# A change to a kernel

A Trainium2 kernel in Tile. Each change is traced through the code before it is run; then its result is given, and at the end why.

## The inputs

From the reference program:

~~~python
D_MODEL = 1024
BATCH = 1
SEQ = 512
DEPTH = 2
N_MIXERS = 4
EXPAND = 2
D_INNER = EXPAND * D_MODEL
EPS = 1e-6
SSD_HEAD_DIM = 64
SSD_HEADS = D_INNER // SSD_HEAD_DIM
SSD_GROUPS = 8
SSD_HPG = SSD_HEADS // SSD_GROUPS
SSD_STATE = 128
SSD_CONV = 5
SSD_CHUNK = 128
SSD_CONV_DIM = D_INNER + 2 * SSD_GROUPS * SSD_STATE
SSD_PROJ = D_INNER + SSD_CONV_DIM + 2 * SSD_HEADS
GLA_HEADS = 4
GLA_DK = D_MODEL // 2 // GLA_HEADS
GLA_DV = D_INNER // GLA_HEADS
GLA_RANK = 16
GLA_NORMALIZER = 16.0
GLA_CHUNK = 64
GLA_QK = GLA_HEADS * GLA_DK
GLA_PROJ = 2 * GLA_QK + 2 * D_INNER + 2 * GLA_RANK
HY_ORDER = 2
HY_SHORT = 3
HY_EMB = 33
HY_BANDS = (HY_EMB - 1) // 2
HY_FFN = 64
HY_INNER = 2
HY_FAST_PCT = 0.3
HY_SLOW_PCT = 1.5
HY_TARGET = 1e-2
HY_PROJ = (HY_ORDER + 2) * D_INNER
HY_FILT = 2 * HY_ORDER * D_INNER
ML_HEADS = 4
ML_DH = D_INNER // ML_HEADS
ML_DK = ML_DH // 2
ML_CONV = 5
ML_CHUNK = 64
ML_PROJ = 3 * D_INNER + 4 * ML_HEADS
~~~

The reference program's inputs, by name, type and shape:

~~~text
x: float32 [1, 512, 1024]
ssd_norm: float32 [1, 1024]
ssd_w_in: float32 [1, 1024, 6208]
ssd_conv_w: float32 [1, 5, 4096]
ssd_conv_b: float32 [1, 4096]
ssd_dt_bias: float32 [1, 2, 32]
ssd_a_log: float32 [1, 2, 32]
ssd_d: float32 [1, 32]
ssd_gnorm: float32 [1, 2048]
ssd_w_out: float32 [1, 2048, 1024]
gla_norm: float32 [1, 1024]
gla_w_in: float32 [1, 1024, 5152]
gla_w_gate: float32 [1, 2, 16, 512]
gla_b_gate: float32 [1, 2, 512]
gla_onorm: float32 [1, 512]
gla_w_out: float32 [1, 2048, 1024]
hy_norm: float32 [0, 1024]
hy_w_in: float32 [0, 1024, 8192]
hy_conv_w: float32 [0, 3, 6144]
hy_conv_b: float32 [0, 6144]
hy_ffn_w_in: float32 [0, 33, 64]
hy_ffn_b_in: float32 [0, 64]
hy_ffn_w_hid: float32 [0, 2, 64, 64]
hy_ffn_b_hid: float32 [0, 2, 64]
hy_ffn_freq: float32 [0, 3, 64]
hy_ffn_w_out: float32 [0, 64, 8192]
hy_d: float32 [0, 2, 2048]
hy_w_out: float32 [0, 2048, 1024]
ml_norm: float32 [0, 1024]
ml_w_in: float32 [0, 1024, 6160]
ml_conv_w: float32 [0, 5, 2048]
ml_conv_b: float32 [0, 2048]
ml_w_q: float32 [0, 4, 512, 256]
ml_w_k: float32 [0, 4, 512, 256]
ml_w_v: float32 [0, 4, 512, 512]
ml_gate_b: float32 [0, 2, 2, 4]
ml_skip: float32 [0, 4, 512]
ml_onorm: float32 [0, 512]
ml_w_out: float32 [0, 2048, 1024]
final_norm: float32 [1024]
~~~

## The kernel

This version passes the check below.

~~~python
from contextlib import ExitStack
import numpy as np
import concourse.bacc as bacc
import concourse.bass as bass
import concourse.tile as tile
from concourse import bass_utils, mybir
from concourse.masks import make_identity
F32 = mybir.dt.float32
F32R = mybir.dt.float32r
U8 = mybir.dt.uint8
AF = mybir.ActivationFunctionType
ALU = mybir.AluOpType
P = 128
L = 512
NT = 4
D = 1024
KD = 8
DI = 2048
EPS = 1e-6
G = 8
X0 = 2048
B0 = 4096
C0 = 5120
DT0 = 6144
GH = 4
GQ0 = 0
GK0 = 512
GV0 = 1024
GZ0 = 3072
GL0 = 5120
RAW_BUFS = 3
SPL_BUFS = 3
LOOK_RAW = 2
LOOK_SPL = 2
class Weights:
    def __init__(self, nc, pool):
        self.nc, self.pool = nc, pool
        self.specs = []
        self.raw = {}
        self.spl = {}
        self.pos = 0
        self.n_raw = 0
        self.n_spl = 0
    def add(self, src, shape, scale=None, pad=None):
        self.specs.append((src, shape, scale, pad))
    def _load(self, i):
        src, (a, b), scale, pad = self.specs[i]
        raw = self.pool.tile([P, 1024], F32, tag="wraw", name=f"wraw{i}", bufs=RAW_BUFS)
        v = raw[:, : a * b].rearrange("p (a b) -> p a b", a=a)
        if pad is None:
            self.nc.sync.dma_start(v, src)
        else:
            self.nc.gpsimd.memset(raw[:, : a * b], 0.0)
            for dst0, s in zip(pad, src):
                self.nc.sync.dma_start(v[:, :, dst0 : dst0 + s.shape[-1]], s)
        self.raw[i] = v
    def _split(self, i):
        nc = self.nc
        _, (a, b), scale, _ = self.specs[i]
        raw = self.raw.pop(i)
        hi = self.pool.tile([P, 1024], F32R, tag="whi", name=f"whi{i}", bufs=SPL_BUFS)
        lo = self.pool.tile([P, 1024], F32R, tag="wlo", name=f"wlo{i}", bufs=SPL_BUFS)
        vh = hi[:, : a * b].rearrange("p (a b) -> p a b", a=a)
        vl = lo[:, : a * b].rearrange("p (a b) -> p a b", a=a)
        if scale is None:
            nc.scalar.copy(vh, raw)
            nc.vector.tensor_tensor(out=vl, in0=raw, in1=vh.bitcast(F32), op=ALU.subtract)
        else:
            for j in range(a):
                g = scale[:, j : j + 1]
                nc.scalar.mul(vh[:, j], raw[:, j], g)
                nc.vector.scalar_tensor_tensor(
                    out=vl[:, j], in0=raw[:, j], scalar=g, in1=vh[:, j].bitcast(F32), op0=ALU.mult, op1=ALU.subtract
                )
        self.spl[i] = (vh, vl)
    def load_ahead(self):
        while self.n_raw < len(self.specs) and self.n_raw <= self.pos + LOOK_RAW:
            self._load(self.n_raw)
            self.n_raw += 1
    def next(self):
        n = len(self.specs)
        while self.n_spl < n and self.n_spl <= self.pos + LOOK_SPL:
            while self.n_raw <= self.n_spl:
                self._load(self.n_raw)
                self.n_raw += 1
            self._split(self.n_spl)
            self.n_spl += 1
        self.load_ahead()
        i = self.pos
        self.pos += 1
        return self.spl.pop(i)
def build(tc, I, out, dbg=None):
    nc = tc.nc
    ctx = ExitStack()
    dbg = dbg or {}
    def dump(name, ap):
        if name in dbg:
            nc.sync.dma_start(dbg[name], ap)
    with ctx:
        cp = ctx.enter_context(tc.tile_pool(name="cp", bufs=1))
        dr = ctx.enter_context(tc.tile_pool(name="dr", bufs=1, space=bass.MemoryType.DRAM))
        ps = ctx.enter_context(tc.tile_pool(name="ps", bufs=1, space=bass.MemoryType.PSUM))
        W = Weights(nc, cp)
        setup = ExitStack()
        ip = setup.enter_context(tc.tile_pool(name="ip", bufs=1))
        def mmb(name):
            return ps.tile([P, 512], F32, tag="mm", name=name, bufs=4)
        def wkb(name):
            return ps.tile([P, 512], F32, tag="wk", name=name, bufs=3)
        def cbb(name):
            return ps.tile([P, 512], F32, tag="cb", name=name, bufs=1)
        def mm3(pt, a, b, first, last):
            nc.tensor.matmul(pt, lhsT=a[0], rhs=b[0], start=first, stop=False)
            nc.tensor.matmul(pt, lhsT=a[0], rhs=b[1], start=False, stop=False)
            nc.tensor.matmul(pt, lhsT=a[1], rhs=b[0], start=False, stop=last)
        def split(hi, lo, src):
            nc.scalar.copy(hi, src)
            nc.vector.tensor_tensor(out=lo, in0=src, in1=hi.bitcast(F32), op=ALU.subtract)
        w_in1, w_out1 = I["ssd_w_in"][0], I["ssd_w_out"][0]
        w_in2, w_out2 = I["gla_w_in"][0], I["gla_w_out"][0]
        h = [cp.tile([P, D], F32, name=f"h{t}") for t in range(NT)]
        nrow = ip.tile([1, D], F32, name="nrow")
        nc.scalar.dma_start(nrow, I["ssd_norm"])
        for t in range(NT):
            nc.sync.dma_start(h[t], I["x"][0, t * P : (t + 1) * P, :])
        nbc2 = cp.tile([P, D], F32, name="nbc2")
        dsk = cp.tile([P, 32], F32, name="dsk")
        stA = ip.tile([P, P], F32, name="stA")
        stB = ip.tile([94, P], F32, name="stB")
        nc.gpsimd.memset(stB, 0.0)
        def small_loads():
            cw = I["ssd_conv_w"][0].rearrange("j (a b) -> j a b", b=P)
            nc.sync.dma_start(stB[92:93, 0:64], I["ssd_dt_bias"].rearrange("o d h -> o (d h)"))
            nc.sync.dma_start(stB[93:94, 0:64], I["ssd_a_log"].rearrange("o d h -> o (d h)"))
            nc.sync.dma_start(stB[0:32], cw[4])
            nc.sync.dma_start(stB[32:64], I["ssd_conv_b"][0].rearrange("(a b) -> a b", b=P))
            nc.sync.dma_start(stB[64:80], I["ssd_gnorm"][0].rearrange("(a b) -> a b", b=P))
            nc.sync.dma_start(stB[80:84], I["gla_onorm"][0].rearrange("(a b) -> a b", b=P))
            nc.sync.dma_start(stB[84:92], I["gla_b_gate"][0].rearrange("d (a b) -> (d a) b", b=P))
            nc.sync.dma_start(stA, cw[0:4].rearrange("j a b -> (j a) b"))
        idn = cp.tile([P, P], F32, name="idn")
        make_identity(nc, idn)
        one = cp.tile([P, P], F32, name="one")
        nc.vector.memset(one, 1.0)
        nhalf = cp.tile([P, 1], F32, name="nhalf")
        nc.vector.memset(nhalf, -0.5)
        ge = cp.tile([P, P], F32, name="ge")
        nc.gpsimd.affine_select(
            out=ge, in_=one, pattern=[[1, P]], compare_op=ALU.is_ge, fill=0.0, base=0, channel_multiplier=-1
        )
        rmf = cp.tile([P, L], F32, name="rmf")
        nc.vector.memset(rmf, 1.0)
        rmb = cp.tile([P, L], F32, name="rmb")
        nc.vector.memset(rmb, 1.0)
        nc.vector.memset(rmf.rearrange("p (c l) -> p c l", l=P)[:, :, 0:1], 0.0)
        nc.vector.memset(rmb.rearrange("p (c l) -> p c l", l=P)[:, :, P - 1 : P], 0.0)
        colA = cp.tile([P, P], F32, name="colA")
        colB = cp.tile([P, 94], F32, name="colB")
        def columns():
            pt = wkb("ptc")
            nc.tensor.transpose(pt[:, 0:94], stB, idn[0:94, 0:94])
            nc.tensor.transpose(pt[:, P : 2 * P], stA, idn)
            nc.scalar.mul(colB[:, 0:64], pt[:, 0:64], 0.5)
            nc.scalar.copy(colB[:, 64:94], pt[:, 64:94])
            nc.scalar.mul(colA, pt[:, P : 2 * P], 0.5)
        gnT, onT, bgT = colB[:, 64:80], colB[:, 80:84], colB[:, 84:92]
        dtbias, alog = colB[0:64, 92:93], colB[0:64, 93:94]
        def cwt(j, a):
            return colA[:, j * 32 + a : j * 32 + a + 1] if j < 4 else colB[:, a : a + 1]
        def cbias(a):
            return colB[:, 32 + a : 33 + a]
        def chan(w, c0, n=P):
            W.add(w[:, c0 : c0 + n].rearrange("(k p) f -> p k f", p=P), (KD, n))
        def tokm(w, c0):
            for kk in range(4):
                W.add(w[kk * 256 : (kk + 1) * 256, c0 : c0 + 512].rearrange("(k p) f -> p k f", p=P), (2, 512))
        def outw(w, r0, scale):
            for hf in range(2):
                for kk in range(2):
                    W.add(
                        w[r0 + kk * 256 : r0 + (kk + 1) * 256, hf * 512 : (hf + 1) * 512].rearrange(
                            "(k p) f -> p k f", p=P
                        ),
                        (2, 512),
                        scale=scale[:, kk * 2 : kk * 2 + 2],
                    )
        for g in range(G):
            if g % 2 == 0:
                tokm(w_in1, (g // 2) * 512)
            if g == 0:
                chan(w_in1, DT0, 64)
            chan(w_in1, B0 + g * P)
            chan(w_in1, C0 + g * P)
            chan(w_in1, X0 + g * 256)
            chan(w_in1, X0 + g * 256 + P)
            if g in (3, 5):
                outw(w_out1, (g // 2 - 1) * 512, gnT[:, 2 * (g - 3) : 2 * (g - 3) + 4])
        outw(w_out1, 2 * 512, gnT[:, 8:12])
        outw(w_out1, 3 * 512, gnT[:, 12:16])
        tokm(w_in2, GV0)
        W.add(
            [w_in2[:, GL0 + 16 * d : GL0 + 16 * (d + 1)].rearrange("(k p) f -> p k f", p=P) for d in range(2)],
            (KD, 64),
            pad=(0, 32),
        )
        for hd in range(GH):
            chan(w_in2, GQ0 + hd * P)
            chan(w_in2, GK0 + hd * P)
            if hd:
                outw(w_out2, (hd - 1) * 512, onT)
            tokm(w_in2, GZ0 + hd * 512)
            if hd + 1 < GH:
                tokm(w_in2, GV0 + (hd + 1) * 512)
        outw(w_out2, 3 * 512, onT)
        uh = cp.tile([P, KD, L], F32R, name="uh")
        ul = cp.tile([P, KD, L], F32R, name="ul")
        def rms(dst, ss, mul, add):
            nc.gpsimd.tensor_scalar(out=dst, in0=ss, scalar1=mul, scalar2=add, op0=ALU.mult, op1=ALU.add)
            nc.gpsimd.tensor_tensor(out=dst, in0=dst, in1=nhalf, op=ALU.pow)
        def norm_T(t, nb, xn):
            sa, sb, sc, rs = (cp.tile([P, 1], F32, tag=f"n{i}", name=f"n{i}", bufs=2) for i in range(4))
            hv = [h[t][:, i * 512 : (i + 1) * 512] for i in range(2)]
            xv = [xn[:, i * 512 : (i + 1) * 512] for i in range(2)]
            nc.scalar.activation(xv[0], hv[0], AF.Square, accum_out=sa)
            nc.gpsimd.tensor_scalar(out=sc, in0=sa, scalar1=1.0 / D, scalar2=EPS, op0=ALU.mult, op1=ALU.add)
            nc.scalar.activation(xv[1], hv[1], AF.Square, accum_out=sb)
            nc.gpsimd.tensor_scalar(out=rs, in0=sb, scalar1=1.0 / D, scalar2=sc, op0=ALU.mult, op1=ALU.add)
            nc.gpsimd.tensor_tensor(out=rs, in0=rs, in1=nhalf, op=ALU.pow)
            for hf in range(2):
                nc.vector.scalar_tensor_tensor(
                    out=xv[hf], in0=hv[hf], scalar=rs, in1=nb[hf], op0=ALU.mult, op1=ALU.mult
                )
                pt = wkb("ptn")
                for k in range(4):
                    nc.tensor.transpose(pt[:, k * P : (k + 1) * P], xv[hf][:, k * P : (k + 1) * P], idn)
                v = pt.rearrange("p (k l) -> p k l", k=4)
                sl = (slice(None), slice(hf * 4, hf * 4 + 4), slice(t * P, (t + 1) * P))
                split(uh[sl], ul[sl], v)
        def proj_ch(m=P):
            wh, wl = W.next()
            pt = mmb("pch")
            for k in range(KD):
                mm3(pt[0:m], (wh[:, k], wl[:, k]), (uh[:, k], ul[:, k]), k == 0, k == KD - 1)
            return pt
        def proj_tok(step=lambda: None):
            pts = [mmb(f"ptk{t}") for t in range(NT)]
            for kk in range(4):
                if kk:
                    step()
                wh, wl = W.next()
                for t in range(NT):
                    sl = slice(t * P, (t + 1) * P)
                    for j in range(2):
                        k = 2 * kk + j
                        mm3(pts[t], (uh[:, k, sl], ul[:, k, sl]), (wh[:, j], wl[:, j]), k == 0, k == KD - 1)
            return pts
        def proj_out(yts, step=lambda: None, done=lambda t, hf: None):
            for hf in range(2):
                pts = [mmb(f"po{t}") for t in range(NT)]
                for kk in range(2):
                    if hf or kk:
                        step()
                    wh, wl = W.next()
                    for t in range(NT):
                        for j in range(2):
                            k = 2 * kk + j
                            mm3(pts[t], yts(k, t), (wh[:, j], wl[:, j]), k == 0, k == 3)
                for t in range(NT):
                    hs = h[t][:, hf * 512 : (hf + 1) * 512]
                    nc.vector.tensor_tensor(out=hs, in0=hs, in1=pts[t], op=ALU.add)
                    done(t, hf)
        nbp = [mmb(f"nb{i}") for i in range(2)]
        for i in range(2):
            nc.tensor.matmul(
                nbp[i], lhsT=one[0:1], rhs=nrow[:, i * 512 : (i + 1) * 512], start=True, stop=True
            )
        W.load_ahead()
        for t in range(NT):
            norm_T(t, [b for b in nbp], ip.tile([P, D], F32, tag="xn", name=f"xn{t}", bufs=2))
        small_loads()
        nc.gpsimd.dma_start(dsk, I["ssd_d"][0].partition_broadcast(P))
        nc.gpsimd.dma_start(nbc2, I["gla_norm"][0].partition_broadcast(P))
        columns()
        dump("uh", uh.bitcast(F32))
        setup.close()
        with tc.tile_pool(name="sp", bufs=1, reuse_waits="tile") as sp:
            TM = {}
            def dt_part():
                pt = proj_ch(64)[0:64]
                def tl(n):
                    return sp.tile([64, L], F32, tag=n, name="d" + n, bufs=4 if n == "xw" else 2)
                v, e, s, q, r = (tl(n) for n in ("th", "et", "wt", "t2", "xw"))
                nc.scalar.activation(v, pt, AF.Identity, bias=dtbias)
                nc.scalar.activation(e, v, AF.Abs)
                nc.scalar.activation(e, e, AF.Exp, scale=-1.0)
                nc.vector.tensor_scalar(out=s, in0=e, scalar1=2.0, scalar2=None, op0=ALU.add)
                nc.vector.reciprocal(s, s)
                nc.vector.tensor_tensor(out=s, in0=s, in1=e, op=ALU.mult)
                nc.vector.tensor_tensor(out=q, in0=s, in1=s, op=ALU.mult)
                nc.vector.tensor_scalar(
                    out=r, in0=q, scalar1=2.0 / 13, scalar2=2.0 / 11, op0=ALU.mult, op1=ALU.add
                )
                nc.vector.tensor_tensor(out=r, in0=r, in1=q, op=ALU.mult)
                for c in (9, 7, 5, 3):
                    nc.vector.scalar_tensor_tensor(
                        out=r, in0=r, scalar=2.0 / c, in1=q, op0=ALU.add, op1=ALU.mult
                    )
                nc.vector.scalar_tensor_tensor(out=r, in0=r, scalar=2.0, in1=s, op0=ALU.add, op1=ALU.mult)
                nc.vector.scalar_tensor_tensor(out=v, in0=v, scalar=0.0, in1=r, op0=ALU.max, op1=ALU.add)
                ea = sp.tile([64, 1], F32, name="ea")
                nc.scalar.activation(ea, alog, AF.Exp)
                la = e
                nc.vector.tensor_scalar(out=la, in0=v, scalar1=ea, scalar2=-1.0, op0=ALU.mult, op1=ALU.mult)
                cum = q
                nc.vector.tensor_tensor_scan(
                    out=cum[0:32], data0=rmf[0:32], data1=la[0:32], initial=0.0, op0=ALU.mult, op1=ALU.add
                )
                nc.vector.tensor_tensor_scan(
                    out=cum[32:64, ::-1], data0=rmb[32:64, ::-1], data1=la[32:64, ::-1], initial=0.0,
                    op0=ALU.mult, op1=ALU.add,
                )
                cumd = dr.tile([G, 4, 8, P], F32, name="cumd")
                for cc in range(4):
                    for d in range(2):
                        nc.gpsimd.dma_start(
                            cumd[:, cc, 4 * d : 4 * d + 4], cum[32 * d : 32 * d + 32, cc * P : (cc + 1) * P]
                        )
                TM["cumd"] = cumd
                pt = wkb("ptd")
                pv = pt.rearrange("p (c k r) -> p c k r", c=4, k=2)
                for c in range(4):
                    nc.tensor.transpose(pv[:, c, 0], v[:, c * P : (c + 1) * P], idn[0:64, 0:64])
                    nc.tensor.transpose(pv[:, c, 1], cum[:, c * P : (c + 1) * P], idn[0:64, 0:64])
                dc = sp.tile([P, 4, 2, 64], F32, name="dc")
                nc.scalar.copy(dc, pv)
                dump("dt", v)
                dump("cum", cum)
                tot = sp.tile([64, 4], F32, name="tot")
                nc.vector.tensor_copy(tot[0:32], cum[0:32].rearrange("p (c l) -> p c l", l=P)[:, :, P - 1])
                nc.vector.tensor_copy(tot[32:64], cum[32:64].rearrange("p (c l) -> p c l", l=P)[:, :, 0])
                rr = sp.tile([64, 4, 64], F32, tag="y", name="rr", bufs=3)
                nc.vector.tensor_tensor(
                    out=rr,
                    in0=idn[0:64, 0:64].unsqueeze(1).to_broadcast([64, 4, 64]),
                    in1=tot.unsqueeze(2).to_broadcast([64, 4, 64]),
                    op=ALU.mult,
                )
                pt = wkb("ptt")
                nc.tensor.matmul(pt[:, 0:256], lhsT=one[0:64], rhs=rr.rearrange("p a b -> p (a b)"), start=True, stop=True)
                totb = sp.tile([P, 4, 64], F32, tag="y", name="totb", bufs=3)
                nc.scalar.copy(totb, pt[:, 0:256].rearrange("p (a b) -> p a b", a=4))
                dt, cu = dc[:, :, 0], dc[:, :, 1]
                diff = sp.tile([P, 4, 32], F32, name="diff")
                nc.vector.tensor_tensor(out=diff, in0=cu[:, :, 32:64], in1=cu[:, :, 0:32], op=ALU.subtract)
                ncb = sp.tile([P, 4, 32], F32, name="ncb")
                nc.vector.tensor_scalar(out=ncb, in0=cu[:, :, 32:64], scalar1=-1.0, scalar2=None, op0=ALU.mult)
                dlt = sp.tile([P, 4, 32], F32, name="dlt")
                nc.vector.tensor_tensor(out=dlt, in0=dt[:, :, 0:32], in1=dt[:, :, 32:64], op=ALU.subtract)
                ex = sp.tile([P, 4, 64], F32, name="ex")
                nc.scalar.activation(ex, cu, AF.Exp)
                ww = sp.tile([P, 4, 64], F32, name="ww")
                nc.vector.tensor_tensor(out=ww, in0=totb, in1=cu, op=ALU.subtract)
                nc.scalar.activation(ww, ww, AF.Exp)
                nc.vector.tensor_tensor(out=ww, in0=ww, in1=dt, op=ALU.mult)
                dec = sp.tile([P, 3, 2, 32], F32, name="dec")
                for j in (1, 2):
                    nc.scalar.activation(dec[:, j, 0], totb[:, j, 0:32], AF.Exp)
                    nc.scalar.activation(dec[:, j, 1], totb[:, 3 - j, 32:64], AF.Exp)
                TM.update(dt=dt, diff=diff, ncb=ncb, dlt=dlt, ex=ex, ww=ww, dec=dec)
            def conv_silu(pt, a, tag):
                cv = sp.tile([P, L], F32, tag=tag, name=f"cv{a}", bufs=2)
                th = sp.tile([P, L], F32, tag="th", name=f"th{a}", bufs=2)
                nc.scalar.activation(cv, pt, AF.Identity, bias=cbias(a), scale=cwt(2, a))
                for j in (1, 3, 0, 4):
                    s = j - 2
                    o0, o1 = max(0, -s), L - max(0, s)
                    nc.vector.scalar_tensor_tensor(
                        out=cv[:, o0:o1], in0=pt[:, o0 + s : o1 + s], scalar=cwt(j, a), in1=cv[:, o0:o1],
                        op0=ALU.mult, op1=ALU.add,
                    )
                nc.scalar.activation(th, cv, AF.Tanh)
                nc.vector.scalar_tensor_tensor(out=cv, in0=th, scalar=1.0, in1=cv, op0=ALU.add, op1=ALU.mult)
                return cv
            def proj_group(g, step):
                b = conv_silu(proj_ch(), 16 + g, "bch")
                step()
                c = conv_silu(proj_ch(), 24 + g, "cch")
                step()
                x0 = conv_silu(proj_ch(), 2 * g, "xch")
                step()
                x1 = conv_silu(proj_ch(), 2 * g + 1, "xch")
                dump(f"b{g}", b)
                dump(f"x{g}", x0)
                return b, c, x0, x1
            def z_gate(pts, pool, n):
                zs = []
                for t in range(NT):
                    z = pool.tile([P, 512], F32, tag="zs", name=f"zs{t}", bufs=n)
                    nc.scalar.activation(z, pts[t], AF.Tanh, scale=0.5)
                    nc.vector.scalar_tensor_tensor(
                        out=z, in0=z, scalar=1.0, in1=pts[t], op0=ALU.add, op1=ALU.mult
                    )
                    zs.append(z)
                return zs
            yT = {}
            def scan_group(g, bcx, zs):
                b, c, x0, x1 = bcx
                hs = slice(4 * g, 4 * g + 4)
                ex, ww, dec = TM["ex"], TM["ww"], TM["dec"]
                csl = [slice(cc * P, (cc + 1) * P) for cc in range(4)]
                def flat(t, d):
                    return t[:, d].rearrange("p a b -> p (a b)")
                bcs = {}
                def load_bc(cc):
                    bct = sp.tile([P, 2, 4, P], F32, tag="bct", name="bct", bufs=2)
                    nc.gpsimd.dma_start(
                        bct.rearrange("p d r l -> p (d r l)"),
                        TM["cumd"][g, cc].rearrange("a l -> (a l)").partition_broadcast(P),
                    )
                    bcs[cc] = bct
                load_bc(0)
                load_bc(1)
                xt = sp.tile([P, 4, 256], F32, tag="xt", name=f"xt{g}", bufs=2)
                for half in range(2):
                    pt = wkb("ptx")
                    for q in range(2):
                        for f, xx in enumerate((x0, x1)):
                            cc = half * 2 + q
                            nc.tensor.transpose(pt[:, q * 256 + f * P : q * 256 + (f + 1) * P], xx[:, csl[cc]], idn)
                    nc.scalar.copy(xt[:, 2 * half : 2 * half + 2], pt.rearrange("p (a b) -> p a b", a=2))
                bt = sp.tile([P, 4, P], F32, tag="bt", name=f"bt{g}", bufs=2)
                pt = wkb("ptb")
                for cc in range(4):
                    nc.tensor.transpose(pt[:, csl[cc]], b[:, csl[cc]], idn)
                nc.scalar.copy(bt, pt.rearrange("p (a b) -> p a b", a=4))
                cb = cbb("cb")
                for cc in range(4):
                    nc.tensor.matmul(cb[:, csl[cc]], lhsT=b[:, csl[cc]], rhs=c[:, csl[cc]], start=True, stop=True)
                yield
                dg = sp.tile([P, 4], F32, tag="dg", name="dg", bufs=2)
                jk = sp.tile([P, P], F32, tag="jk", name="jk", bufs=2)
                for cc in range(4):
                    nc.vector.scalar_tensor_tensor(
                        out=jk, in0=cb[:, csl[cc]], scalar=1.0, in1=idn, op0=ALU.mult, op1=ALU.mult,
                        accum_out=dg[:, cc : cc + 1],
                    )
                coef = sp.tile([P, 4, 4], F32, tag="coef", name="coef", bufs=2)
                nc.vector.tensor_tensor(
                    out=coef, in0=TM["dt"][:, :, 32 + 4 * g : 36 + 4 * g],
                    in1=dg.unsqueeze(2).to_broadcast([P, 4, 4]), op=ALU.mult,
                )
                nc.vector.tensor_tensor(
                    out=coef, in0=coef, in1=dsk[:, hs].unsqueeze(1).to_broadcast([P, 4, 4]), op=ALU.add
                )
                yh = sp.tile([P, 2, L], F32R, tag="yh", name=f"yh{g}", bufs=3)
                yl = sp.tile([P, 2, L], F32R, tag="yl", name=f"yl{g}", bufs=3)
                yT[g] = (yh, yl)
                ms, ys, S, xw = {}, {}, [], {}
                def wx(cc):
                    t = sp.tile([P, 2, 4, 64], F32, tag="xw", name=f"xw{cc}", bufs=4)
                    lo, hi = (0 if cc < 3 else 1), (2 if cc > 0 else 1)
                    wv = ww[:, cc].rearrange("p (d r) -> p d r", d=2)[:, lo:hi, hs]
                    n = hi - lo
                    nc.vector.tensor_tensor(
                        out=t[:, lo:hi],
                        in0=xt[:, cc].rearrange("p (r q) -> p r q", r=4).unsqueeze(1).to_broadcast([P, n, 4, 64]),
                        in1=wv.unsqueeze(3).to_broadcast([P, n, 4, 64]),
                        op=ALU.mult,
                    )
                    xw[cc] = t
                def states():
                    for j in range(3):
                        if j < 2:
                            wx(j)
                            wx(3 - j)
                        pt = wkb("pts")
                        nc.tensor.matmul(pt[:, 0:256], lhsT=bt[:, j], rhs=flat(xw[j], 0), start=True, stop=True)
                        nc.tensor.matmul(
                            pt[:, 256:512], lhsT=bt[:, 3 - j], rhs=flat(xw[3 - j], 1), start=True, stop=True
                        )
                        s = sp.tile([P, 2, 4, 64], F32, tag="st", name=f"st{j}", bufs=4)
                        pv = pt.rearrange("p (d r q) -> p d r q", d=2, r=4)
                        if j == 0:
                            nc.scalar.copy(s, pv)
                        else:
                            nc.vector.tensor_tensor(
                                out=s, in0=S[-1], in1=dec[:, j, :, hs].unsqueeze(3).to_broadcast([P, 2, 4, 64]),
                                op=ALU.mult,
                            )
                            nc.vector.tensor_tensor(out=s, in0=s, in1=pv, op=ALU.add)
                        S.append(s)
                def weights(cc):
                    bct = bcs.pop(cc)
                    et = sp.tile([P, 4, P], F32, tag="et", name="et", bufs=2)
                    wt = sp.tile([P, 4, P], F32, tag="wt", name="wt", bufs=2)
                    for r in range(4):
                        hh = 4 * g + r
                        nc.vector.scalar_tensor_tensor(
                            out=et[:, r], in0=bct[:, 0, r], scalar=TM["diff"][:, cc, hh : hh + 1], in1=bct[:, 1, r],
                            op0=ALU.add, op1=ALU.min,
                        )
                        nc.scalar.activation(et[:, r], et[:, r], AF.Exp, bias=TM["ncb"][:, cc, hh : hh + 1])
                        nc.scalar.activation(
                            wt[:, r], ge, AF.Identity, scale=TM["dlt"][:, cc, hh : hh + 1],
                            bias=TM["dt"][:, cc, 32 + hh : 33 + hh],
                        )
                    nc.vector.tensor_tensor(out=et, in0=et, in1=wt, op=ALU.mult)
                    nc.vector.tensor_tensor(
                        out=et, in0=et, in1=cb[:, csl[cc]].unsqueeze(1).to_broadcast([P, 4, P]), op=ALU.mult
                    )
                    ms[cc] = et
                    if cc < 2:
                        load_bc(cc + 2)
                def outputs(cc):
                    sl, et = csl[cc], ms.pop(cc)
                    pi = wkb("pti")
                    lo, hi = (0 if cc > 0 else 1), (2 if cc < 3 else 1)
                    if lo == 0:
                        nc.tensor.matmul(pi[:, 0:256], lhsT=c[:, sl], rhs=flat(S[cc - 1], 0), start=True, stop=True)
                    if hi == 2:
                        nc.tensor.matmul(pi[:, 256:512], lhsT=c[:, sl], rhs=flat(S[2 - cc], 1), start=True, stop=True)
                    n = hi - lo
                    t2 = sp.tile([P, 2, 4, 64], F32, tag="t2", name="t2", bufs=2)
                    ev = ex[:, cc].rearrange("p (d r) -> p d r", d=2)[:, lo:hi, hs]
                    nc.vector.tensor_tensor(
                        out=t2[:, lo:hi],
                        in0=pi.rearrange("p (d r q) -> p d r q", d=2, r=4)[:, lo:hi],
                        in1=ev.unsqueeze(3).to_broadcast([P, n, 4, 64]),
                        op=ALU.mult,
                    )
                    xc = sp.tile([P, 256], F32, tag="xc", name="xc", bufs=2)
                    for r in range(4):
                        q = slice(r * 64, (r + 1) * 64)
                        nc.scalar.mul(xc[:, q], xt[:, cc, q], coef[:, cc, r : r + 1])
                    py = wkb("pyi")
                    for r in range(4):
                        nc.tensor.matmul(
                            py[:, r * 64 : (r + 1) * 64], lhsT=et[:, r], rhs=xt[:, cc, r * 64 : (r + 1) * 64],
                            start=True, stop=True,
                        )
                    y = sp.tile([P, 256], F32, tag="y", name="y", bufs=3)
                    for i, d in enumerate(range(lo, hi)):
                        nc.vector.tensor_tensor(out=y, in0=xc if i == 0 else y, in1=flat(t2, d), op=ALU.add)
                    nc.vector.tensor_tensor(out=y, in0=y, in1=py[:, 0:256], op=ALU.add)
                    gz = zs[cc][:, (g % 2) * 256 : (g % 2 + 1) * 256]
                    nc.vector.tensor_tensor(out=y, in0=y, in1=gz, op=ALU.mult)
                    ss = sp.tile([P, 1], F32, tag="ss", name="ss", bufs=3)
                    rs = sp.tile([P, 1], F32, tag="rs", name="rs", bufs=3)
                    nc.scalar.activation(xc, y, AF.Square, scale=1.0 / 16, accum_out=ss)
                    rms(rs, ss, 1.0, 4 * EPS)
                    nc.scalar.mul(y, y, rs)
                    ys[cc] = y
                def transposed(half):
                    pt = wkb("pty")
                    for q in range(2):
                        y = ys.pop(2 * half + q)
                        for f in range(2):
                            nc.tensor.transpose(
                                pt[:, (f * 2 + q) * P : (f * 2 + q + 1) * P], y[:, f * P : (f + 1) * P], idn
                            )
                    ls = slice(half * 256, (half + 1) * 256)
                    split(yh[:, :, ls], yl[:, :, ls], pt.rearrange("p (f l) -> p f l", f=2))
                weights(0)
                yield
                states()
                yield
                weights(1)
                yield
                outputs(0)
                yield
                weights(2)
                yield
                outputs(1)
                yield
                weights(3)
                yield
                transposed(0)
                outputs(2)
                yield
                outputs(3)
                yield
                transposed(1)
            def yts1(pr):
                def f(k, t):
                    yh, yl = yT[2 * pr + k // 2]
                    sl = slice(t * P, (t + 1) * P)
                    return yh[:, k % 2, sl], yl[:, k % 2, sl]
                return f
            zs = {}
            grp = {}
            for g in range(G + 1):
                it = iter(scan_group(g - 1, grp.pop(g - 1), zs[(g - 1) // 2])) if g else iter(())
                left = [10, 4 * ((g % 2 == 0 and g < G) + (g < G) + (g in (3, 5, 8)))]
                def step():
                    n = -(-left[0] // max(left[1], 1))
                    left[0] -= n
                    left[1] -= 1
                    for _ in range(n):
                        next(it, None)
                if g < G:
                    if g % 2 == 0:
                        zs[g // 2] = z_gate(proj_tok(step), sp, 6)
                        step()
                    if g == 0:
                        dt_part()
                    grp[g] = proj_group(g, step)
                    step()
                if g in (3, 5, 8):
                    proj_out(yts1(g // 2 - 1 if g < 8 else 2), step)
                for _ in it:
                    pass
            proj_out(yts1(3))
        for t in range(NT):
            dump(f"h1_{t}", h[t])
        with tc.tile_pool(name="gp", bufs=1, reuse_waits="tile") as gp:
            nb2 = gp.tile([P, 4, D], F32, tag="big", name="nb2")
            n2 = [nbc2[:, i * 512 : (i + 1) * 512] for i in range(2)]
            wg = gp.tile([64, 512], F32, tag="gy", name="wg", bufs=2)
            for d in range(2):
                nc.gpsimd.dma_start(wg[32 * d : 32 * d + 16], I["gla_w_gate"][0, d])
            mk3 = gp.tile([P, P], F32, name="mk3")
            nc.vector.tensor_tensor(out=mk3, in0=one, in1=idn, op=ALU.add)
            lef = gp.tile([P, P], F32, tag="xx0", name="lef")
            nc.vector.tensor_tensor(out=lef, in0=mk3, in1=ge, op=ALU.subtract)
            mle = gp.tile([P, P], U8, name="mle")
            nc.vector.tensor_scalar(out=mle, in0=lef, scalar1=0.5, scalar2=None, op0=ALU.is_gt)
            for t in range(NT):
                norm_T(t, n2, nb2[:, t])
            def v_part(pts):
                vs = []
                for t in range(NT):
                    vh = gp.tile([P, 512], F32R, tag="vh", name="vh", bufs=5)
                    vl = gp.tile([P, 512], F32R, tag="vl", name="vl", bufs=5)
                    split(vh, vl, pts[t])
                    vs.append((vh, vl))
                return vs
            lgc = gp.tile([P, 8, L], F32, tag="big", name="lgc")
            def gates():
                pt = proj_ch(64)
                gl = gp.tile([64, L], F32, tag="bds", name="gl")
                nc.scalar.copy(gl, pt[0:64])
                ab = []
                for i in range(8):
                    d, hd = i // 4, i % 4
                    pt = wkb("ptg")
                    nc.tensor.matmul(
                        pt, lhsT=wg[32 * d : 32 * d + 16, hd * P : (hd + 1) * P], rhs=gl[32 * d : 32 * d + 16],
                        start=True, stop=True,
                    )
                    a = gp.tile([P, L], F32, tag=f"sc{i}", name=f"ab{i}")
                    nc.scalar.activation(a, pt, AF.Abs, bias=bgT[:, i : i + 1])
                    nc.vector.tensor_scalar(
                        out=lgc[:, i], in0=pt, scalar1=bgT[:, i : i + 1], scalar2=0.0, op0=ALU.add, op1=ALU.min
                    )
                    nc.scalar.activation(a, a, AF.Exp, scale=-1.0)
                    ab.append(a)
                for i in range(8):
                    nc.scalar.activation(ab[i], ab[i], AF.Ln, bias=1.0)
                for i in range(8):
                    a = ab[i]
                    nc.vector.tensor_tensor(out=a, in0=lgc[:, i], in1=a, op=ALU.subtract)
                    if i < 4:
                        nc.vector.tensor_tensor_scan(
                            out=lgc[:, i], data0=rmf, data1=a, initial=0.0, op0=ALU.mult, op1=ALU.add
                        )
                    else:
                        nc.vector.tensor_tensor_scan(
                            out=lgc[:, i, ::-1], data0=rmb[:, ::-1], data1=a[:, ::-1], initial=0.0,
                            op0=ALU.mult, op1=ALU.add,
                        )
            def b4(t):
                return t.rearrange("p (c l) -> p c l", l=P)
            def qk_part(hd):
                q = gp.tile([P, L], F32, tag="q", name=f"q{hd}", bufs=1)
                k = gp.tile([P, L], F32, tag="k", name=f"k{hd}", bufs=1)
                nc.scalar.mul(q, proj_ch(), float(P) ** -0.5)
                nc.scalar.copy(k, proj_ch())
                return q, k
            def att_part(hd, q, k):
                res = []
                q4, k4 = b4(q), b4(k)
                for d in range(2):
                    cu = b4(lgc[:, d * 4 + hd])
                    im, it = ((63, P - 1), (64, 0))[d]
                    qb, kb = (slice(1, 4), slice(0, 3)) if d == 0 else (slice(0, 3), slice(1, 4))
                    cm = gp.tile([P, 4, P], F32, tag="cm", name="cm", bufs=1)
                    ee = gp.tile([P, 4, P], F32, tag="ee", name="ee", bufs=2)
                    sc = [gp.tile([P, 4, P], F32, tag=f"sc{d * 4 + i}", name=f"sc{d * 4 + i}") for i in range(4)]
                    xx = gp.tile([P, 2, P], F32, tag=f"xx{d}", name="xx")
                    qm, km, qt, kt = sc
                    s16 = 1.0 / 16
                    eT = gp.tile([P, 4], F32, tag=f"eT{d}", name="eT", bufs=2)
                    nc.scalar.activation(eT, cu[:, :, it], AF.Exp, scale=s16)
                    nc.vector.tensor_tensor(
                        out=cm, in0=cu, in1=cu[:, :, im : im + 1].to_broadcast([P, 4, P]), op=ALU.subtract
                    )
                    nc.scalar.activation(ee, cm, AF.Exp, scale=s16)
                    nc.vector.tensor_tensor(out=qm, in0=ee, in1=q4, op=ALU.mult)
                    nc.scalar.activation(ee, cm, AF.Exp, scale=-s16)
                    nc.vector.tensor_tensor(out=km, in0=ee, in1=k4, op=ALU.mult)
                    e3 = gp.tile([P, 4, P], F32, tag="ee", name="e3", bufs=2)
                    nc.scalar.activation(e3[:, qb], cu[:, qb], AF.Exp, scale=s16)
                    if d == 0:
                        nc.vector.tensor_tensor(out=qt[:, 0:2], in0=e3[:, 1:3], in1=q4[:, 1:3], op=ALU.mult)
                        nc.vector.tensor_tensor(out=qt[:, 3], in0=e3[:, 3], in1=q4[:, 3], op=ALU.mult)
                        nc.scalar.mul(qt[:, 2], qt[:, 3], eT[:, 2:3])
                        nc.scalar.mul(xx, qt[:, 1:3], eT[:, 1:2])
                    else:
                        nc.vector.tensor_tensor(out=qt[:, 0], in0=e3[:, 0], in1=q4[:, 0], op=ALU.mult)
                        nc.vector.tensor_tensor(out=qt[:, 2:4], in0=e3[:, 1:3], in1=q4[:, 1:3], op=ALU.mult)
                        nc.scalar.mul(qt[:, 1], qt[:, 0], eT[:, 1:2])
                        nc.scalar.mul(xx, qt[:, 1:3], eT[:, 2:3])
                    nc.vector.tensor_tensor(
                        out=cm[:, kb], in0=cu[:, kb, it : it + 1].to_broadcast([P, 3, P]), in1=cu[:, kb], op=ALU.subtract
                    )
                    nc.scalar.activation(cm[:, kb], cm[:, kb], AF.Exp, scale=s16)
                    nc.vector.tensor_tensor(out=kt[:, kb], in0=cm[:, kb], in1=k4[:, kb], op=ALU.mult)
                    res.append((qm, km, qt, kt, xx))
                (qmf, kmf, qtf, ktf, xf), (qmb, kmb, qtb, ktb, xb) = res
                def fl(t):
                    return t.rearrange("p a b -> p (a b)")
                bd = cbb("bd")
                for J in range(4):
                    nc.tensor.matmul(bd[:, J * P : (J + 1) * P], lhsT=kmb[:, J], rhs=qmb[:, J], start=True, stop=True)
                bds = gp.tile([P, 4, P], F32, tag="bds", name="bds")
                nc.vector.tensor_tensor(
                    out=bds, in0=b4(bd), in1=mk3.unsqueeze(1).to_broadcast([P, 4, P]), op=ALU.mult
                )
                att = []
                for J in range(4):
                    pt = wkb("pta")
                    nc.tensor.matmul(pt[:, J * P : (J + 1) * P], lhsT=kmf[:, J], rhs=qmf[:, J], start=True, stop=True)
                    mm = lambda a, bb, l, r: nc.tensor.matmul(
                        pt[:, a * P : bb * P], lhsT=l, rhs=r, start=True, stop=True
                    )
                    if J == 0:
                        mm(1, 2, ktf[:, 0], qtf[:, 0])
                        mm(2, 4, ktf[:, 0], fl(xf))
                    elif J == 1:
                        mm(0, 1, ktb[:, 1], qtb[:, 0])
                        mm(2, 4, ktf[:, 1], fl(qtf[:, 1:3]))
                    elif J == 2:
                        mm(0, 2, ktb[:, 2], fl(qtb[:, 1:3]))
                        mm(3, 4, ktf[:, 2], qtf[:, 3])
                    else:
                        mm(0, 2, ktb[:, 3], fl(xb))
                        mm(2, 3, ktb[:, 3], qtb[:, 3])
                    nc.vector.copy_predicated(out=pt[:, J * P : (J + 1) * P], mask=mle, data=bds[:, J])
                    ah = gp.tile([P, L], F32R, tag="ah", name="ah", bufs=4)
                    al = gp.tile([P, L], F32R, tag="al", name="al", bufs=4)
                    split(ah, al, pt)
                    att.append((ah, al))
                return att
            yg = {}
            def o_part(hd, att, vs, zs):
                yh = gp.tile([P, 4, L], F32R, tag="gyh", name=f"gyh{hd}")
                yl = gp.tile([P, 4, L], F32R, tag="gyl", name=f"gyl{hd}")
                yg[hd] = (yh, yl)
                ys = {}
                def trans(t):
                    y = ys.pop(t)
                    sl = slice(t * P, (t + 1) * P)
                    pt = wkb("ptyg")
                    for f in range(4):
                        nc.tensor.transpose(pt[:, f * P : (f + 1) * P], y[:, f * P : (f + 1) * P], idn)
                    split(yh[:, :, sl], yl[:, :, sl], b4(pt))
                for t in range(NT):
                    sl = slice(t * P, (t + 1) * P)
                    po = wkb("pto")
                    for J in range(4):
                        ah, al = att[J]
                        mm3(po, (ah[:, sl], al[:, sl]), vs[J], J == 0, J == 3)
                    y = gp.tile([P, 512], F32, tag="gy", name="gy", bufs=2)
                    ss = gp.tile([P, 1], F32, tag="ss", name="ss", bufs=3)
                    rs = gp.tile([P, 1], F32, tag="rs", name="rs", bufs=3)
                    nc.scalar.activation(y, po, AF.Square, accum_out=ss)
                    rms(rs, ss, 1.0 / 128, 4 * EPS)
                    nc.vector.scalar_tensor_tensor(out=y, in0=po, scalar=rs, in1=zs[t], op0=ALU.mult, op1=ALU.mult)
                    ys[t] = y
                    if t:
                        trans(t - 1)
                trans(NT - 1)
            def yts2(hd):
                def f(k, t):
                    yh, yl = yg[hd]
                    sl = slice(t * P, (t + 1) * P)
                    return yh[:, k, sl], yl[:, k, sl]
                return f
            vs = v_part(proj_tok())
            gates()
            for hd in range(GH):
                q, k = qk_part(hd)
                att = att_part(hd, q, k)
                if hd:
                    proj_out(yts2(hd - 1))
                zs = z_gate(proj_tok(), gp, 5)
                o_part(hd, att, vs, zs)
                if hd + 1 < GH:
                    vs = v_part(proj_tok())
            nb3 = gp.tile([P, 4, D], F32, tag="big", name="nb3")
            nc.gpsimd.dma_start(nb3[:, 0], I["final_norm"].partition_broadcast(P))
            part = {}
            def final(t, hf):
                hs = h[t][:, hf * 512 : (hf + 1) * 512]
                nb = nb3[:, 0, hf * 512 : (hf + 1) * 512]
                ss = gp.tile([P, 1], F32, tag="ss", name="ss", bufs=3)
                if hf == 0:
                    o = gp.tile([P, 512], F32, tag=f"sc{t}", name=f"o{t}")
                    se = gp.tile([P, 1], F32, tag=f"se{t}", name=f"se{t}")
                    nc.scalar.activation(o, hs, AF.Square, accum_out=ss)
                    nc.gpsimd.tensor_scalar(out=se, in0=ss, scalar1=1.0 / D, scalar2=EPS, op0=ALU.mult, op1=ALU.add)
                    nc.vector.tensor_tensor(out=o, in0=hs, in1=nb, op=ALU.mult)
                    part[t] = (o, se)
                    return
                o, se = part[t]
                o2 = gp.tile([P, 512], F32, tag=f"sc{4 + t}", name=f"o2{t}")
                rs = gp.tile([P, 1], F32, tag="rs", name="rs", bufs=3)
                nc.scalar.activation(o2, hs, AF.Square, accum_out=ss)
                nc.gpsimd.tensor_scalar(out=rs, in0=ss, scalar1=1.0 / D, scalar2=se, op0=ALU.mult, op1=ALU.add)
                nc.gpsimd.tensor_tensor(out=rs, in0=rs, in1=nhalf, op=ALU.pow)
                nc.vector.scalar_tensor_tensor(out=o2, in0=hs, scalar=rs, in1=nb, op0=ALU.mult, op1=ALU.mult)
                nc.sync.dma_start(out[0, t * P : (t + 1) * P, 512:1024], o2)
                nc.scalar.mul(o, o, rs)
                nc.scalar.dma_start(out[0, t * P : (t + 1) * P, 0:512], o)
            proj_out(yts2(GH - 1), done=final)
NAMES = (
    "x", "ssd_norm", "ssd_w_in", "ssd_conv_w", "ssd_conv_b", "ssd_dt_bias", "ssd_a_log", "ssd_d", "ssd_gnorm",
    "ssd_w_out", "gla_norm", "gla_w_in", "gla_w_gate", "gla_b_gate", "gla_onorm", "gla_w_out", "final_norm",
)
def kernel(**inputs):
    arrs = {n: np.ascontiguousarray(np.asarray(inputs[n])) for n in NAMES}
    nc = bacc.Bacc("TRN2", target_bir_lowering=False, num_devices=1)
    aps = {
        n: nc.dram_tensor(f"in_{n}_dram", a.shape, mybir.dt.from_np(a.dtype), kind="ExternalInput").ap()
        for n, a in arrs.items()
    }
    o = nc.dram_tensor("out_dram", (1, L, D), F32, kind="ExternalOutput").ap()
    with tile.TileContext(nc) as tc:
        build(tc, aps, o)
    res = bass_utils.run_bass_kernel_spmd(nc, [{f"in_{n}_dram": a for n, a in arrs.items()}], core_ids=[0])
    return np.asarray(res.results[0]["out_dram"])
~~~

## The check

Each version is built for the chip and then run in the instruction-level simulator with its race detector on. The run must end, and the outputs must be finite and agree with the reference within bounds. A version can fail by a data race, a semaphore race, a deadlock, NaN or inf, wrong values, a read of memory that it has not written, or a refusal by the build. The simulator fills memory that was never written with NaN and refuses most reads of bytes that still belong to an earlier tile. Tile gives a tile its slot at its first write; tiles of one tag take their slots in the order in which the code first writes them, while other ready work may be reordered; a deadlock over slots is found when the kernel is built. The race detector takes semaphore waits and drains, with what follows from them, as order. Queue order serves between TensorE's matmuls and transposes, except in the row-tile case below; on another engine it does not order a compute instruction's write after an earlier compute instruction's read, whatever the distance. It also counts as data races, when nothing orders them, two engines on one PSUM bank and 32-partition quadrant, reads included; two matmuls from different row tiles of one tiling mode into one bank and quadrant; and two Pool instructions in which different Q7 cores both read or both write the same 16 partitions, the cores being counted from each operand's start partition. A wait on an engine's compute instruction covers its earlier compute instructions. Most reads of SBUF or PSUM bytes last written under another tensor's name are refused, padding included.

## Change 1, to the kernel above

~~~diff
--- before.py
+++ after.py
@@ -148,6 +148,8 @@
         nc.gpsimd.affine_select(
             out=ge, in_=one, pattern=[[1, P]], compare_op=ALU.is_ge, fill=0.0, base=0, channel_multiplier=-1
         )
+        mlt = cp.tile([P, P], U8, name="mlt")
+        nc.vector.tensor_scalar(out=mlt, in0=ge, scalar1=0.5, scalar2=None, op0=ALU.is_lt)
         rmf = cp.tile([P, L], F32, name="rmf")
         nc.vector.memset(rmf, 1.0)
         rmb = cp.tile([P, L], F32, name="rmb")
@@ -288,8 +290,8 @@
             def dt_part():
                 pt = proj_ch(64)[0:64]
                 def tl(n):
-                    return sp.tile([64, L], F32, tag=n, name="d" + n, bufs=4 if n == "xw" else 2)
-                v, e, s, q, r = (tl(n) for n in ("th", "et", "wt", "t2", "xw"))
+                    return sp.tile([64, L], F32, tag=n, name="d" + n, bufs=4 if n in ("xw", "st") else 2)
+                v, e, s, q, r = (tl(n) for n in ("th", "st", "xch", "t2", "xw"))
                 nc.scalar.activation(v, pt, AF.Identity, bias=dtbias)
                 nc.scalar.activation(e, v, AF.Abs)
                 nc.scalar.activation(e, e, AF.Exp, scale=-1.0)
@@ -350,12 +352,10 @@
                 totb = sp.tile([P, 4, 64], F32, tag="y", name="totb", bufs=3)
                 nc.scalar.copy(totb, pt[:, 0:256].rearrange("p (a b) -> p a b", a=4))
                 dt, cu = dc[:, :, 0], dc[:, :, 1]
-                diff = sp.tile([P, 4, 32], F32, name="diff")
-                nc.vector.tensor_tensor(out=diff, in0=cu[:, :, 32:64], in1=cu[:, :, 0:32], op=ALU.subtract)
-                ncb = sp.tile([P, 4, 32], F32, name="ncb")
-                nc.vector.tensor_scalar(out=ncb, in0=cu[:, :, 32:64], scalar1=-1.0, scalar2=None, op0=ALU.mult)
-                dlt = sp.tile([P, 4, 32], F32, name="dlt")
-                nc.vector.tensor_tensor(out=dlt, in0=dt[:, :, 0:32], in1=dt[:, :, 32:64], op=ALU.subtract)
+                eb = sp.tile([P, 4, 64], F32, name="eb")
+                nc.vector.tensor_scalar(out=eb, in0=dt, scalar1=1e-38, scalar2=None, op0=ALU.max)
+                nc.scalar.activation(eb, eb, AF.Ln)
+                nc.vector.tensor_tensor(out=eb, in0=eb, in1=cu, op=ALU.subtract)
                 ex = sp.tile([P, 4, 64], F32, name="ex")
                 nc.scalar.activation(ex, cu, AF.Exp)
                 ww = sp.tile([P, 4, 64], F32, name="ww")
@@ -366,7 +366,7 @@
                 for j in (1, 2):
                     nc.scalar.activation(dec[:, j, 0], totb[:, j, 0:32], AF.Exp)
                     nc.scalar.activation(dec[:, j, 1], totb[:, 3 - j, 32:64], AF.Exp)
-                TM.update(dt=dt, diff=diff, ncb=ncb, dlt=dlt, ex=ex, ww=ww, dec=dec)
+                TM.update(dt=dt, eb=eb, ex=ex, ww=ww, dec=dec)
             def conv_silu(pt, a, tag):
                 cv = sp.tile([P, L], F32, tag=tag, name=f"cv{a}", bufs=2)
                 th = sp.tile([P, L], F32, tag="th", name=f"th{a}", bufs=2)
@@ -412,7 +412,7 @@
                     return t[:, d].rearrange("p a b -> p (a b)")
                 bcs = {}
                 def load_bc(cc):
-                    bct = sp.tile([P, 2, 4, P], F32, tag="bct", name="bct", bufs=2)
+                    bct = sp.tile([P, 2, 4, P], F32, tag="bct", name="bct", bufs=4)
                     nc.gpsimd.dma_start(
                         bct.rearrange("p d r l -> p (d r l)"),
                         TM["cumd"][g, cc].rearrange("a l -> (a l)").partition_broadcast(P),
@@ -491,20 +491,17 @@
                         S.append(s)
                 def weights(cc):
                     bct = bcs.pop(cc)
-                    et = sp.tile([P, 4, P], F32, tag="et", name="et", bufs=2)
-                    wt = sp.tile([P, 4, P], F32, tag="wt", name="wt", bufs=2)
-                    for r in range(4):
-                        hh = 4 * g + r
-                        nc.vector.scalar_tensor_tensor(
-                            out=et[:, r], in0=bct[:, 0, r], scalar=TM["diff"][:, cc, hh : hh + 1], in1=bct[:, 1, r],
-                            op0=ALU.add, op1=ALU.min,
-                        )
-                        nc.scalar.activation(et[:, r], et[:, r], AF.Exp, bias=TM["ncb"][:, cc, hh : hh + 1])
-                        nc.scalar.activation(
-                            wt[:, r], ge, AF.Identity, scale=TM["dlt"][:, cc, hh : hh + 1],
-                            bias=TM["dt"][:, cc, 32 + hh : 33 + hh],
-                        )
-                    nc.vector.tensor_tensor(out=et, in0=et, in1=wt, op=ALU.mult)
+                    for d in range(2):
+                        for r in range(4):
+                            i = d * 32 + 4 * g + r
+                            nc.scalar.activation(
+                                bct[:, d, r], bct[:, d, r], AF.Identity, bias=TM["eb"][:, cc, i : i + 1]
+                            )
+                    et = bct[:, 0]
+                    nc.vector.copy_predicated(
+                        out=et, mask=mlt.unsqueeze(1).to_broadcast([P, 4, P]), data=bct[:, 1]
+                    )
+                    nc.scalar.activation(et, et, AF.Exp)
                     nc.vector.tensor_tensor(
                         out=et, in0=et, in1=cb[:, csl[cc]].unsqueeze(1).to_broadcast([P, 4, P]), op=ALU.mult
                     )
@@ -618,7 +615,7 @@
             wg = gp.tile([64, 512], F32, tag="gy", name="wg", bufs=2)
             for d in range(2):
                 nc.gpsimd.dma_start(wg[32 * d : 32 * d + 16], I["gla_w_gate"][0, d])
-            mk3 = gp.tile([P, P], F32, name="mk3")
+            mk3 = one
             nc.vector.tensor_tensor(out=mk3, in0=one, in1=idn, op=ALU.add)
             lef = gp.tile([P, P], F32, tag="xx0", name="lef")
             nc.vector.tensor_tensor(out=lef, in0=mk3, in1=ge, op=ALU.subtract)
~~~

### Trace

1. The hunks in order.
- H1: new `mlt`, U8 [128,128] in `cp`, written by VectorE from `ge` with `is_lt` 0.5.
- H2: in `dt_part`, `e` moves from tag "et" to "st" (bufs 4), and `s` from "wt" to "xch" (bufs 2).
- H3: `diff`, `ncb`, `dlt` are replaced by `eb` [128,4,64] = ln(max(dt,1e-38)) − cu.
- H4: `TM` carries `eb`.
- H5: tag "bct" goes from 2 to 4 bufs.
- H6: `weights` works in place in `bct`: eight Identity activations, one `copy_predicated`, one Exp. `et` becomes the view `bct[:, 0]`; tags "et" and "wt" vanish.
- H7: `mk3` becomes the tile `one`, overwritten in place.

2. H1. `ge` is written by the `affine_select` just above: column − partition ≥ 0, so `ge[s,l]` = 1 for l ≥ s. `mlt[s,l]` = 1 for l < s. All 128×128 bytes are written under the name `mlt` before any read. It is a VectorE SBUF-to-SBUF compare costing 128 bytes per partition, and the GpSimd write of `ge` reaches it as a Tile dependency.

3. H2, tag "st". `e` is [64,512] fp32, 2 KiB per partition, equal to `st{j}` [128,2,4,64], and both sites say `bufs=4`. `e` (alias `la`) is last read by the two `tensor_tensor_scan` lines in `dt_part`, before the first `states()`, which runs at g=1. No slot cycle forms.

4. H2, tag "xch". `s` takes slot 0 and is last read by `scalar_tensor_tensor(out=r, in0=r, scalar=2.0, in1=s, ...)`. Group 0's x0 takes the other slot; x1 waits for `s`, whose readers depend only on `v` and `e`. Both sites say bufs 2 and 2 KiB. The wait is met inside `dt_part`.

5. H3, writers and range. `dt` and `cu` are views of `dc`, fully written by `nc.scalar.copy(dc, pv)`. `eb` is fully written three times in place before `weights(0)`. `dt` is a softplus: max(v,0) plus a positive `r`, so the floor 1e-38 acts only if `r` underflows. Then Ln gets a value just under the smallest normal fp32, about −87.5. How Ln treats a subnormal input the Trainium skill does not say; the input draw is left out, and the case needs a pre-activation near −87.

6. H5 and H6, slots of "bct". Lifetimes now extend to the `py` matmuls in `outputs(cc)`, which read `et`. Per group: `load_bc(0)`, `load_bc(1)` at the start, `load_bc(2)` at the end of `weights(0)`, `load_bc(3)` at the end of `weights(1)`. All four are requested before `outputs(0)`; four slots are needed only to hold them all at once, and four exist. Group g+1's `load_bc(0)` needs group g's tile 0, released after `outputs(0)`; `for _ in it: pass` finishes group g in program order first. Could a waiting DMA block the GpSimd queue ahead of `rms`? The `rms` calls of group g precede those loads in the code, and the release of tile 0 depends on the `py` matmuls of `outputs(0)`, which do not need the `rms` calls of group g. Group 7 repeats the pattern with nothing after it.

7. Space. "bct" grows by 2×4 KiB = 8 KiB; "et" and "wt" free 2×2 KiB each, 8 KiB. `diff`, `ncb`, `dlt` free 1536 bytes and `eb` takes 1024: `sp` shrinks by 512 bytes. `cp` grows by 128 bytes; `gp` loses `mk3`, 512 bytes. Both phases end up 384 bytes smaller.

8. H6, indices. `bct[s,d,r,l]` = cum of direction d, head 4g+r, token l, written by the broadcast DMA over all 1024 elements. The bias column is `i = d*32+4g+r`: g=0 gives 0..3 and 32..35; g=3 gives 12..15 and 44..47; g=7 gives 28..31 and 60..63, inside 64. After the activations, d=0 holds cf[l] − cf[s] + ln dtf[s], and d=1 holds cb[l] − cb[s] + ln dtb[s].

9. H6, values against the old code. Old exponent: min(cf[l]+cb[s]−cf[s], cb[l]) − cb[s] = min(cf[l]−cf[s], cb[l]−cb[s]). For l ≥ s the forward term is ≤ 0 and the backward ≥ 0, so forward was taken, times `wt` = dtf. For l < s backward was taken, times dtb. New: the mask puts backward where l < s and keeps forward where l ≥ s; Exp then gives exp(Δ)·dt. On the diagonal both give dtf, and `coef` still adds dtb from `TM["dt"]`, which is kept. The Exp follows the selection, so the positive differences are never exponentiated and no inf arises. The result now passes through Ln and Exp instead of a product; the Trainium skill, "ScalarE: Activation LUTs", reports exp within about 187 ULP over [-10,10], and the old code already paid that Exp.

10. H6, ordering. The DMA write, eight ScalarE writes, the VectorE predicated write, the ScalarE Exp, the VectorE multiply and the TensorE reads all touch one tile, so Tile sees each RAW and WAR pair. No explicit waits were removed: the deleted block held only Tile-made ones. The read of PSUM `cb` is unchanged and still precedes any later `cbb`.

11. H6, the `copy_predicated` operands. All lie in SBUF and start at partition 0, so the inputs share a quadrant and the hang condition in the Trainium skill, "VectorE: DVE Perf Modes", is not met; that page also says the back end refuses differing start partitions, which these do not have. `out` and `data` are disjoint, contiguous 512-element halves of a partition's row, shaped [128,4,128]. The mask is [128,4,128] with a zero step in the middle. Is that legal? The partition comes from dim 0, the later steps are 0 and 1 within the row, and it is a source, three dims in all. The shapes agree element for element. Whether the builder or simulator merges the contiguous operands to [128,512] while the mask stays [128,4,128], nothing shown says.

12. H7. Readers of `one`: the `affine_select`, the `nbp` matmuls, and `lhsT=one[0:64]` in `dt_part`, all before the overwrite in program order and tracked as WAR on a `cp` tile that is still open. The in-place add has identical in and out patterns and runs once: `mk3` = 1 + idn. `lef` = mk3 − ge gives 1 on the diagonal, 1 for l < s, 0 above, as before. `bds` reads `mk3` with 2 on the diagonal, as before. No later line needs `one` as ones.

13. Weighing. Slots suffice (steps 3, 4, 6), space falls (7), every new read has a writer under its name (2, 5, 8), and the arithmetic matches the old form (9, 12). The riskiest new access is the `copy_predicated` with a broadcast mask over `bct`; `mask=mlt.unsqueeze(1).to_broadcast([P, 4, P])` gives it the shape of `bct[:, 0]` and `bct[:, 1]`. A refusal of that operand is the remaining possibility, not a certain fault. The version is expected to pass.

Verdict before the run: it passes the check (chance of passing: 66 in 100).

### Result

The version passed the check.

## Why change 1 passed

A near version produced NaN or inf:

~~~text
NonfiniteError: dt.float32@bct_1582_set+384:[[1024, 128], [1, 128]]_acted has 987 nonfinite elements, 6.024169921875%
~~~

From that version to this one:

~~~diff
--- before.py
+++ after.py
@@ -496,5 +496,5 @@
                             i = d * 32 + 4 * g + r
                             nc.scalar.activation(
-                                bct[:, d, r], bct[:, d, r], AF.Exp, bias=TM["eb"][:, cc, i : i + 1]
+                                bct[:, d, r], bct[:, d, r], AF.Identity, bias=TM["eb"][:, cc, i : i + 1]
                             )
                     et = bct[:, 0]
@@ -502,4 +502,5 @@
                         out=et, mask=mlt.unsqueeze(1).to_broadcast([P, 4, P]), data=bct[:, 1]
                     )
+                    nc.scalar.activation(et, et, AF.Exp)
                     nc.vector.tensor_tensor(
                         out=et, in0=et, in1=cb[:, csl[cc]].unsqueeze(1).to_broadcast([P, 4, P]), op=ALU.mult
~~~

The riskiest place is the exponent in `weights`. After the eight biased activations, `bct[:, 0]` holds cf[l] − cf[s] + ln dtf[s] for every pair. `la` is negative, so cf[l] − cf[s] is ≥ 0 for l < s, and fp32 exp overflows above about 88.7.

The old code was protected by `op1=ALU.min` ahead of its Exp, and the change removes that. The order of three lines replaces it:
- `AF.Identity` only adds the bias.
- `copy_predicated` with `mlt` puts the backward exponent where l < s.
- `nc.scalar.activation(et, et, AF.Exp)` then sees only differences ≤ 0 plus ln dt.

The near version applied `AF.Exp` before the selection. Its message names `bct_1582_set+384` with pattern `[[1024, 128], [1, 128]]`. Offset 384 = 3×128 is `bct[:, 0, 3]`, the forward direction with r = 3. 987 of 16384 elements is 6.02%, which fits inside the 8128 positions with l < s, so these are likely overflows there. The message names neither the group nor the chunk.

The deciding rule comes from the message and the check: a nonfinite result of an activation stops the run, even one that a later line would overwrite. By the code, `copy_predicated` would have replaced those elements. Whether the near version gives right outputs on a chip is not run.

The trace in hindsight. Step 9 decided it: "The Exp follows the selection, so the positive differences are never exponentiated".

Step 11 left the broadcast mask of `copy_predicated` open. The result shows that the build and the simulator accept it; the chip is not run.

Step 5's doubt about Ln of 1e-38 rested on the left-out input draw. It did no harm on these inputs and is otherwise open.

Step 6's "four slots are needed" is not run; the pass shows only that four suffice. The pass also confirms that the space counted in step 7 fits.

To carry over. When a change replaces a `min` or clamp ahead of an Exp with a masked selection between two exponent tiles, check that the selection comes before the Exp. The discarded triangle holds positive exponents that can overflow, and the simulator stops on them even if they are overwritten later.
